# A change to a kernel

A Trainium2 kernel in raw Bass. Each change is traced through the code before it is run; then its result is given, and at the end why.

## The inputs

From the reference program:

~~~python
D_MODEL = 1024
BATCH = 1
SEQ = 1024
DEPTH = 1
HEAD_DIM = 64
BLOCK = 128
NEG_INF = -1e30
A_HEADS = 8
A_KV_HEADS = 2
A_WINDOW = 128
B_HEADS = 8
B_PATTERNS = ((128, 1), (512, 4), (2048, 16))
C_HEADS = 8
IDX_HEADS = 4
IDX_DIM = 64
TOPK_MAX = 256
D_HEADS = 8
N_BRANCH = 4
BRANCH_WIDTH = 8 * HEAD_DIM
N_ALIBI_HEADS = A_HEADS + B_HEADS + C_HEADS
D_FF = 2816
CONV_WIDTH = 3
LN_EPS = 1e-5
DEEPNORM_ALPHA = (2 * DEPTH) ** 0.25
DEEPNORM_BETA = (8 * DEPTH) ** -0.25
IN_SPLIT_SIZES = (
    A_HEADS * HEAD_DIM, A_KV_HEADS * HEAD_DIM, A_KV_HEADS * HEAD_DIM,
    B_HEADS * HEAD_DIM, B_HEADS * HEAD_DIM, B_HEADS * HEAD_DIM,
    C_HEADS * HEAD_DIM, HEAD_DIM, HEAD_DIM, IDX_HEADS * IDX_DIM, IDX_DIM, IDX_HEADS,
    D_HEADS * HEAD_DIM, D_HEADS * HEAD_DIM, D_HEADS * HEAD_DIM, D_HEADS,
)
IN_WIDTH = sum(IN_SPLIT_SIZES)
kernel_name = "hybrid_gated_parallel_mixer_deepnorm"
_drawn_inputs = setup_inputs
def setup_inputs(seed: int = 0) -> dict:
    key = jax.random.key(seed)
    ks = jax.random.split(key, 17)
    nrm = lambda k, shape, scale: jax.random.normal(k, shape, jnp.float32) * scale
    return {
        "x": nrm(ks[0], (BATCH, SEQ, D_MODEL), 1.0),
        "w_in": nrm(ks[1], (DEPTH, D_MODEL, IN_WIDTH), D_MODEL ** -0.5),
        "b_forget": jnp.linspace(1.0, 6.0, D_HEADS, dtype=jnp.float32)[None] + nrm(ks[2], (DEPTH, D_HEADS), 0.1),
        "sinks": nrm(ks[3], (DEPTH, A_HEADS), 0.5),
        "w_branch": nrm(ks[4], (DEPTH, N_BRANCH, BRANCH_WIDTH, D_MODEL), BRANCH_WIDTH ** -0.5),
        "w_gate": nrm(ks[5], (DEPTH, D_MODEL, N_BRANCH * D_MODEL), D_MODEL ** -0.5),
        "b_gate": nrm(ks[6], (DEPTH, N_BRANCH * D_MODEL), 0.1),
        "w_out": nrm(ks[7], (DEPTH, D_MODEL, D_MODEL), DEEPNORM_BETA * D_MODEL ** -0.5),
        "ln1_g": 1.0 + nrm(ks[8], (DEPTH, D_MODEL), 0.02),
        "ln1_b": nrm(ks[9], (DEPTH, D_MODEL), 0.02),
        "w_up": nrm(ks[10], (DEPTH, D_MODEL, D_FF), D_MODEL ** -0.5),
        "w_ffn_gate": nrm(ks[11], (DEPTH, D_MODEL, D_FF), D_MODEL ** -0.5),
        "conv_w": nrm(ks[12], (DEPTH, CONV_WIDTH, D_FF), CONV_WIDTH ** -0.5),
        "conv_b": nrm(ks[13], (DEPTH, D_FF), 0.02),
        "w_down": nrm(ks[14], (DEPTH, D_FF, D_MODEL), DEEPNORM_BETA * D_FF ** -0.5),
        "ln2_g": 1.0 + nrm(ks[15], (DEPTH, D_MODEL), 0.02),
        "ln2_b": nrm(ks[16], (DEPTH, D_MODEL), 0.02),
    }
def setup_inputs(seed=0):
    import zlib
    import numpy as np
    out = dict(_drawn_inputs(seed))
    spreads = {}
    factors = {'sinks': 6.62,
     'b_gate': 7.101,
     'ln1_g': 2.854,
     'ln1_b': 2.708,
     'conv_b': 8.0,
     'ln2_g': 2.863,
     'ln2_b': 2.858}
    for name, (base, spread) in spreads.items():
        noise = np.random.default_rng([zlib.crc32(name.encode()), seed]).standard_normal(out[name].shape)
        drawn = base * np.exp(spread * noise) if base else spread * noise
        out[name] = jnp.asarray(drawn.astype(out[name].dtype))
    for name, factor in factors.items():
        out[name] = (out[name] * factor).astype(out[name].dtype)
    return out
~~~

## The kernel

This version passes the check below. Parts that the changes do not touch are left out, as marked.

~~~python
import math
from contextlib import ExitStack
import numpy as np
import concourse.bass as bass
from concourse import mybir
F32 = mybir.dt.float32
F32R = mybir.dt.float32r
BF16 = mybir.dt.bfloat16
U32 = mybir.dt.uint32
U8 = mybir.dt.uint8
ALU = mybir.AluOpType
ACT = mybir.ActivationFunctionType
P = 128
D_MODEL = 1024
SEQ = 1024
NTOK = SEQ // P
NKT = D_MODEL // P
HALF = 512
HD = 64
HEADS = 8
IDX_HEADS = 4
TOPK = 256
# ... lines 23 to 28 stand in the diff
A, B, C, D = range(4)
SPLITS = (512, 128, 128, 512, 512, 512, 512, 64, 64, 256, 64, 4, 512, 512, 512, 8)
(AQ, AK, AV, BQ, BK, BV, CQ, CK, CV, IQ, IK, IW, DQ, DK, DV, DF) = np.cumsum((0,) + SPLITS[:-1]).tolist()
IN_WIDTH = sum(SPLITS)
Q_COL = {A: AQ, B: BQ, C: CQ, D: DQ}
# ... lines 34 to 36 left out
SLOPES = {A: SLOPE[0::3], B: SLOPE[1::3], C: SLOPE[2::3]}
SCALE = HD ** -0.5
DIST0 = SEQ - P
FIRST_TOPK = TOPK // P
SC_OFF = {}
# ... lines 42 to 46 left out
PT_SLOTS = 3
PROB_SLOTS = 4
TOPK_PARTS = 8
BRANCH_ORDER = (B, A, C, D)
# ... lines 51 to 55 left out
    def next(self, k=1):
        self.n += k
        return self.n
# ... lines 59 to 65 left out
def steps():
    out = [("x",), ("iq", 0), ("iq", 1), ("ik",), ("f",), ("scores",)]
    for nb, br in enumerate(BRANCH_ORDER):
# ... lines 69 to 72 left out
        if br == B:
            out += [("lncount",)]
        for pr in range(HEADS // 2):
            out += [("q", br, pr)]
            if br in (B, D):
# ... lines 78 to 84 stand in the diff
def build_layer(nc, x, w_in, b_forget, sinks, w_branch, w_gate, b_gate, w_out, ln1_g, ln1_b,
                w_up, w_ffn_gate, conv_w, conv_b, w_down, ln2_g, ln2_b, out):
    STEPS = steps()
    ctx = ExitStack()
    def sem(name):
        return ctx.enter_context(nc.semaphore(name))
    def sb(name, shape, dt=F32, scope=ctx):
        return scope.enter_context(nc.sbuf_tensor(name, shape, dt))
    with ctx:
        act_hi = sb("act_hi", [P, NKT, SEQ], F32R)
        act_lo = sb("act_lo", [P, NKT, SEQ], F32R)
        mid = sb("mid", [P, NKT, SEQ])
        w_raw = sb("w_raw", [P, 2, 1024])
        w_hi = sb("w_hi", [P, 2, 1024], F32R)
        w_lo = sb("w_lo", [P, 2, 1024], F32R)
# ... lines 100 to 103 left out
        stat = sb("stat", [P, 64])
        mixer = ExitStack()
        heads = sb("heads", [P, 8, SEQ], F32R, mixer)
        o_t = sb("o_t", [P, 4, SEQ], F32, mixer)
        score = sb("score", [P, SC_COLS], F32, mixer)
        prob = sb("prob", [P, PROB_SLOTS - 1, SEQ], F32, mixer)
        pt_hi = sb("pt_hi", [P, PT_SLOTS, HALF], F32R, mixer)
        pt_lo = sb("pt_lo", [P, PT_SLOTS, HALF], F32R, mixer)
        bias = sb("bias", [P, SEQ], F32, mixer)
        dist = sb("dist", [P, SEQ], F32, mixer)
# ... lines 114 to 119 left out
        forget = sb("forget", [P, 1], F32, mixer)
        sink = sb("sink", [P, HEADS], F32, mixer)
        sink_neg = sb("sink_neg", [P, HEADS], F32, mixer)
        mixer.close()
        ffn = ExitStack()
# ... lines 125 to 133 stand in the diff
        chunk = [chunk2[:, 0:HALF], chunk2[:, HALF:1024]]
        obank = [obank2[:, 0:HALF], obank2[:, HALF:1024]]
        c_dram = nc.dram_tensor("c_forget", [HEADS, SEQ], F32, kind="Internal").ap()
        x_loaded = [sem(f"x_loaded{k}") for k in range(4)]
        params_loaded = sem("params_loaded")
        consts_ready = sem("consts_ready")
        raw_loaded = [sem(f"raw_loaded{k}") for k in range(2)]
        hi_ready = sem("hi_ready")
        lo_ready = sem("lo_ready")
        down_used = sem("down_used")
        pair_full = sem("pair_full")
        pair_free = sem("pair_free")
        chunk_full = sem("chunk_full")
        chunk_free = sem("chunk_free")
        obank_full = sem("obank_full")
        obank_free = sem("obank_free")
# ... lines 150 to 157 left out
        vec_part = sem("vec_part")
# ... lines 159 to 162 left out
        xres_loaded = [sem(f"xres_loaded{k}") for k in range(2)]
        split_done = sem("split_done")
        ln_loaded = sem("ln_loaded")
        out_ready = sem("out_ready")
        out_stored = sem("out_stored")
        block = ctx.enter_context(nc.Block())
        count_junk = o_top[:, :].bitcast(U8).rearrange("p (s x) -> p s x", s=2)
        v_view = heads[:, 6:8, :].rearrange("p s x -> p (s x)").rearrange(
            "p (t h c) -> p t h c", h=2, c=P)
        v_view1 = heads[:, 6:8, :].rearrange("p s x -> p (s x)")[:, 0:NTOK * P].rearrange(
# ... lines 173 to 178 stand in the diff
            if k < PROB_SLOTS - 1:
                return prob[:, k, :]
# ... lines 181 to 220 stand in the diff
            splits, probs = Tally(), Tally()
            def next_pair():
                u = pairs.next() - 1
                if u >= 2:
                    pe.wait_ge(pair_free, u - 1)
                return pair[u % 2]
            def next_chunk():
                u = chunks.next() - 1
                if u >= 2:
                    pe.wait_ge(chunk_free, u - 1)
                return chunk[u % 2]
            def weights(kt, cols):
                g = ring.next() - 1
                pe.wait_ge(hi_ready, g + 1)
                pe.wait_ge(lo_ready, g + 1)
                return ring_view(w_hi, g, kt, cols), ring_view(w_lo, g, kt, cols)
            def project(x_hi, x_lo, kt=NKT, cols=P):
                for _ in project_parts(x_hi, x_lo, kt, cols):
                    pass
# ... lines 240 to 245 stand in the diff
                            last = nc.tensor.matmul(dst[0:cols, s:s + HALF], w[:, k, :], a[:, k, s:s + HALF],
                                                    start=(k == 0 and n == 0), stop=(k == kt - 1 and n == 2))
# ... lines 248 to 254 stand in the diff
                    for j in range(4):
                        last = nc.tensor.transpose(t[:, j * P:(j + 1) * P],
                                                   src[:, (4 * c + j) * P:(4 * c + j + 1) * P], ident[:])
                    last.then_inc(chunk_full, 1)
            def stacked_scores(q, k_hi, k_lo, n, mask_at=None):
                dst = next_pair()
                for s, m in pieces(n):
                    masked = mask_at is not None and s <= mask_at < s + m
                    nc.tensor.matmul(dst[:, s:s + m], q, k_hi[:, s:s + m], start=True, stop=False)
                    last = nc.tensor.matmul(dst[:, s:s + m], q, k_lo[:, s:s + m], start=False, stop=not masked)
                    if masked:
                        last = nc.tensor.matmul(dst[:, mask_at:mask_at + P], ident_b[:], causal_b[:],
                                                start=False, stop=True)
                last.then_inc(pair_full, 1)
            def attention(br, pr, filler):
# ... lines 270 to 322 left out
                for u in range(n_units + 2):
# ... lines 324 to 329 left out
                    if u == 2:
                        pe.wait_ge(chunk_free, chunk_base[0])
# ... lines 332 to 336 left out
            def filler_of(at):
                nxt = STEPS[at + 1]
                if nxt[0] == "q":
                    yield from project_parts(act_hi, act_lo)
                    early.add(at + 1)
                    if STEPS[at + 2][0] == "k":
                        yield from project_parts(act_hi, act_lo)
                        early.add(at + 2)
# ... lines 345 to 351 stand in the diff
                if kind == "x":
                    for t in range(NTOK):
                        if t % 2 == 0:
                            pe.wait_ge(x_loaded[t // 2], 16)
                        for c in range(2):
                            dst = next_chunk()
                            for j in range(4):
                                k = 4 * c + j
                                last = nc.tensor.transpose(dst[:, j * P:(j + 1) * P],
                                                           mid[:, t, k * P:(k + 1) * P], ident[:])
                            last.then_inc(chunk_full, 1)
                    pe.wait_ge(chunk_free, chunks.n)
# ... lines 364 to 368 left out
                elif kind in ("v", "ik", "kv_c"):
                    project(act_hi, act_lo)
                    if kind != "v" or step[1] == A:
                        pe.wait_ge(pair_free, pairs.n)
                        transpose_tokens(staged)
                elif kind == "scores":
                    pe.wait_ge(chunk_free, chunks.n)
                    pe.wait_ge(pair_free, pairs.n)
# ... lines 377 to 380 left out
                elif kind == "attn":
                    attention(step[1], step[2], filler_of(at))
                elif kind == "merge":
                    for dt in range(NKT):
                        if dt >= 1:
                            project(act_hi, act_lo)
# ... lines 387 to 405 stand in the diff
                                k = 4 * c + j
# ... lines 407 to 415 stand in the diff
                    banks = [pair[0], pair[1], chunk2, obank2]
                    for half in range(2):
                        for k in range(NFF):
                            hi, lo = weights(NKT, P)
                            hi = hi.rearrange("p k c -> p (k c)")
# ... lines 421 to 428 stand in the diff
                                        pe.wait_ge(pair_free, pairs.n - 1)
                                        pairs.next()
                                    elif t == 1:
                                        pe.wait_ge(pair_free, pairs.n - 1)
                                        pairs.next()
                                    elif t == 2:
                                        pe.wait_ge(chunk_free, chunks.n)
                                        chunks.next(2)
                                    else:
                                        pe.wait_ge(obank_free, obanks.n)
                                        obanks.next(2)
                                for s in (0, HALF):
                                    for m, (l, r) in enumerate(((hh, hi), (hh, lo), (hl, hi))):
                                        last = nc.tensor.matmul(banks[t][:, s:s + HALF], l[:, t * P:(t + 1) * P],
                                                                r[:, s:s + HALF], start=(k == 0 and m == 0),
                                                                stop=(k == NFF - 1 and m == 2))
                                    if k == NFF - 1 and t >= 2:
                                        last.then_inc((chunk_full, obank_full)[t - 2], 1)
                                if k == NFF - 1 and t < 2:
                                    last.then_inc(pair_full, 1)
# ... lines 449 to 454 left out
        def _(sp):
            ring, heads_loaded = Tally(), Tally()
            for k in range(4):
                sp.dma_start(mid[:, 2 * k:2 * k + 2, :],
                             x[0, 2 * k * P:(2 * k + 2) * P, :].rearrange("(t p) d -> p t d", p=P)
                             ).then_inc(x_loaded[k], 16)
            sp.dma_start(forget[HD:HD + HEADS, :], b_forget[0].rearrange("(h a) -> h a", a=1)).then_inc(params_loaded, 16)
            sp.dma_start(sink[:, :], sinks[0].partition_broadcast(P)).then_inc(params_loaded, 16)
# ... lines 463 to 469 left out
            def forget_bias(h):
                if h == 0:
                    sp.wait_ge(c_stored, 16)
                sp.wait_ge(bias_used, h + 1)
# ... lines 474 to 480 stand in the diff
                    sp.dma_start(ring_view(w_raw, g, kt, cols), dram).then_inc(raw_loaded[g % 2], 16)
# ... lines 482 to 487 stand in the diff
            sp.wait_ge(out_stored, 16 * NTOK)
        @block.scalar
        def _(act):
            ring, pairs, chunks, obanks, pts, mine = Tally(), Tally(), Tally(), Tally(), Tally(), Tally()
            vparts = Tally()
# ... lines 493 to 505 stand in the diff
            def pair_in():
                u = pairs.next() - 1
                act.wait_ge(pair_full, u + 1)
                return pair[u % 2]
            def chunk_in():
                c = chunks.next() - 1
                act.wait_ge(chunk_full, c + 1)
# ... lines 513 to 518 stand in the diff
                    h, e, i, k0, n = units[u]
                    act.wait_ge(pair_free, pairs.next())
                    last = nc.scalar.activation(prob_slot(br, u)[:, 0:n], prob_slot(br, u)[:, 0:n], ACT.Exp,
                                                bias=stat[:, u % 4:u % 4 + 1], scale=-1.0,
                                                accum_out=stat[:, 4 + u % 4:5 + u % 4])
                    if br == A:
                        last = nc.scalar.activation(stat[:, 8 + u % 4:9 + u % 4], sink[:, h:h + 1], ACT.Exp,
                                                    bias=stat[:, u % 4:u % 4 + 1])
                    last.then_inc(exp_done, 1)
                def pt(u):
                    h, e, i, k0, n = units[u]
                    for s, m in pieces(n):
                        t = chunk_in()
                        c = pts.next() - 1
                        if c >= PT_SLOTS:
                            what, value = pt_released[c - PT_SLOTS]
                            act.wait_ge({"pv": pv_used, "bank": obank_full}[what], value)
# ... lines 536 to 561 left out
            for step in STEPS:
# ... lines 563 to 608 left out
                elif kind == "scores":
                    act.wait_ge(c_ready, 1)
                    act.dma_start(c_dram, prob[HD:HD + HEADS, 0, :]).then_inc(c_stored, 16)
                    n_s = 0
                    for i in range(FIRST_TOPK, NTOK):
                        n = (i + 1) * P
                        for h in range(IDX_HEADS):
# ... lines 616 to 618 left out
                            else:
                                act.wait_ge(pair_free, pairs.n - 2)
# ... lines 621 to 624 left out
                elif kind == "osplit":
                    for k in range(4):
                        act.wait_ge(obank_free, obanks.n)
                        part(o_hi[:, k, :], o_t[:, k, :])
# ... lines 629 to 669 stand in the diff
                        src = pair_in()
                        ahead()
                        if ft >= 1:
                            act.wait_ge(pair_free, pairs.n - 1)
                        part(conv_s[:, :], src[:, :], ACT.Identity, scale=convw[:, 2, ft:ft + 1],
                             bias=convb[:, ft:ft + 1])
                        act.wait_ge(pair_free, pairs.n)
# ... lines 677 to 714 stand in the diff
                                        base=0, pattern=[[-1, P]], channel_multiplier=1))
            own(nc.gpsimd.tensor_copy(ident_b[:], ident[:]))
            own(nc.gpsimd.memset(causal_neg[:], 0.0))
            own(nc.gpsimd.affine_select(out=causal_neg[:], in_=causal_neg[:], compare_op=ALU.is_ge, fill=-HUGE,
# ... lines 719 to 729 left out
            nc.gpsimd.tensor_scalar(sink_neg[:], sink[:], -1.0, None, ALU.mult).then_inc(consts_ready, 1)
# ... lines 731 to 744 left out
        def _(dve):
            pairs, chunks, obanks, parts, own_steps = Tally(), Tally(), Tally(), Tally(), Tally()
            pts, exps_done, cb = Tally(), Tally(), Tally()
            def own(ins):
                ins.then_inc(vec_step, 1)
                dve.wait_ge(vec_step, own_steps.next())
            def pair_in():
                u = pairs.next() - 1
                dve.wait_ge(pair_full, u + 1)
                return pair[u % 2]
            def chunk_in():
                c = chunks.next() - 1
                dve.wait_ge(chunk_full, c + 1)
                return chunk[c % 2]
            def act_wrote():
                dve.wait_ge(act_part, parts.next())
# ... lines 761 to 901 left out
            def v_lo():
                for c in range(2):
                    t = chunk_in().rearrange("p (t h c) -> p t h c", h=2, c=HD)
                    b = slice(4 * c, 4 * c + 4)
                    lo_part(v_view[:, b, :, HD:P], t, v_view[:, b, :, 0:HD]).then_inc(chunk_free, 1)
            def lo_part(dst, src, hi, waits=1):
# ... lines 908 to 924 stand in the diff
            def topk_parts(parts):
                if obanks.n:
                    dve.wait_ge(obank_free, obanks.n)
                for _ in range(parts):
# ... lines 929 to 931 left out
            for step in STEPS:
# ... lines 933 to 994 left out
                elif kind == "scores":
                    for i in range(FIRST_TOPK, NTOK):
                        n = (i + 1) * P
                        s = score[:, SC_OFF[i]:SC_OFF[i] + n]
                        for h in range(IDX_HEADS):
# ... lines 1000 to 1007 left out
                            ins.then_inc(pair_free, 1)
                            dve.wait_ge(pair_free, pairs.n)
# ... lines 1010 to 1014 left out
                elif kind == "osplit":
                    for k in range(4):
                        last = lo_part(o_lo[:, k, :], o_t[:, k, :], o_hi[:, k, :])
                    last.then_inc(split_done, 1)
                elif kind == "merge":
                    for dt in range(NKT):
                        gate = prob[:, dt % 2, :]
                        pairs.next()
# ... lines 1023 to 1028 stand in the diff
                        else:
# ... lines 1030 to 1066 stand in the diff
                        src = pair_in()
                        act_wrote()
                        for back in (1, 2):
                            ins = nc.vector.scalar_tensor_tensor(
                                conv_s[:, back:SEQ], src[:, 0:SEQ - back],
                                convw[:, NCONV - 1 - back, ft:ft + 1], conv_s[:, back:SEQ], ALU.mult, ALU.add)
                            if back == 1:
                                own(ins)
                        ins.then_inc(pair_free, 1)
                        src = pair_in()
# ... lines 1077 to 1107 stand in the diff
    for step in steps():
        if step[0] != "attn":
            continue
        for h, e, i, k0, n in units_of(step[1], step[2]):
            for s, m in pieces(n):
# ... lines 1113 to 1121 left out
def kernel(**inputs):
# ... lines 1123 to 1126 left out
    for name in _INS:
        a = np.ascontiguousarray(inputs[name])
        arrays[f"in_{name}"] = a
        args.append(nc.dram_tensor(f"in_{name}", a.shape, mybir.dt.from_np(a.dtype), kind="ExternalInput").ap())
    args.append(nc.dram_tensor("layer_out", (1, SEQ, D_MODEL), F32, kind="ExternalOutput").ap())
# ... lines 1132 to 1134 left out
~~~

## The check

Each version is built for the chip and then run in the instruction-level simulator with its race detector on. The run must end, and the outputs must be finite and agree with the reference within bounds. A version can fail by a data race, a semaphore race, a deadlock, NaN or inf, wrong values, a read of memory that it has not written, or a refusal by the build. The simulator fills memory that was never written with NaN and refuses most reads of bytes that still belong to an earlier tile.

## Change 1, to the kernel above

~~~diff
--- before.py
+++ after.py
@@ -23,6 +23,7 @@
 D_FF = 2816
 NFF = D_FF // P
 NCONV = 3
+H_SLOTS = 8
 LN_EPS = 1e-5
 ALPHA = 2.0 ** 0.25
 HUGE = 1e30
@@ -78,7 +79,7 @@
                 out += [("k", br, pr), ("v", br, pr)]
             out += [("attn", br, pr)]
         out += [("osplit", br), ("merge", br, nb == 0)]
-    out += [("msplit",), ("outproj",), ("ln1",), ("up",), ("down",)]
+    out += [("outproj",), ("up",), ("down",)]
     return out
 def pieces(n, size=HALF):
     return [(s, min(size, n - s)) for s in range(0, n, size)]
@@ -125,9 +126,14 @@
         h_t = sb("h_t", [P, NFF, SEQ], F32, ffn)
         conv_s = sb("conv_s", [P, SEQ], F32, ffn)
         gelu_s = sb("gelu_s", [P, SEQ], F32, ffn)
+        h_hi = sb("h_hi", [P, H_SLOTS, HALF], F32R, ffn)
+        h_lo = sb("h_lo", [P, H_SLOTS, HALF], F32R, ffn)
         ffn.close()
-        ln1_gb = o_t[:, 0:2, :]
-        ln2_g_s, ln2_b_s = conv_s, gelu_s
+        between = ExitStack()
+        wo_late = sb("wo_late", [P, 2, 4, D_MODEL], F32R, between)
+        wo_early = sb("wo_early", [P, 2, 4, D_MODEL], F32R, between)
+        between.close()
+        ln_g, ln_b = bias, dist
         pair = [ctx.enter_context(nc.psum_tensor(f"pair{k}", [P, 1024], F32)) for k in range(2)]
         chunk2 = ctx.enter_context(nc.psum_tensor("chunk2", [P, 1024], F32))
         obank2 = ctx.enter_context(nc.psum_tensor("obank2", [P, 1024], F32))
@@ -173,6 +179,7 @@
             "p (t c) -> p t c", c=P)
         staged = prob[:, 2, :]
         o_hi, o_lo = heads[:, 0:4, :], heads[:, 4:8, :]
+        ring_list = []
         tile_released = []
         def prob_slot(br, u):
             k = u % PROB_SLOTS
@@ -181,40 +188,51 @@
             return {A: bias[:, HALF:SEQ], B: mid[:, 4, :], C: bias[:, :], D: score[:, 0:SEQ]}[br]
         def w_tile(src, c0, cols, kt=NKT):
             return src.rearrange("(k p) c -> p k c", p=P)[:, 0:kt, c0:c0 + cols]
+        def wo_source(k):
+            return (w_out[0, k * P:(k + 1) * P, :].rearrange("p (k c) -> p k c", k=NKT), NKT, P, k)
+        def wo_tile(part, k):
+            return wo_early[:, part, k, :] if k < 4 else wo_late[:, part, k - 4, :]
         def ring_sources(step):
             kind = step[0]
             win = w_in[0]
             if kind == "iq":
-                return [(w_tile(win, IQ + P * step[1], P), NKT, P)]
+                return [(w_tile(win, IQ + P * step[1], P), NKT, P, None)]
             if kind == "ik":
-                return [(w_tile(win, IK, P), NKT, P)]
+                return [(w_tile(win, IK, P), NKT, P, None)]
             if kind == "f":
-                return [(w_tile(win, DF - HD, HD + HEADS), NKT, HD + HEADS)]
+                return [(w_tile(win, DF - HD, HD + HEADS), NKT, HD + HEADS, None)]
             if kind == "kv_c":
-                return [(w_tile(win, CK, P), NKT, P)]
+                return [(w_tile(win, CK, P), NKT, P, None)]
             if kind in ("q", "k", "v"):
                 col = {"q": Q_COL, "k": K_COL, "v": V_COL}[kind][step[1]]
-                return [(w_tile(win, col + P * step[2], P), NKT, P)]
+                return [(w_tile(win, col + P * step[2], P), NKT, P, None)]
             if kind == "merge":
                 br, res = step[1], []
                 for dt in range(NKT):
-                    res.append((w_tile(w_gate[0], br * D_MODEL + dt * P, P), NKT, P))
-                    res.append((w_tile(w_branch[0, br], dt * P, P, 4), 4, P))
+                    res.append((w_tile(w_gate[0], br * D_MODEL + dt * P, P), NKT, P, None))
+                    res.append((w_tile(w_branch[0, br], dt * P, P, 4), 4, P, None))
+                    if br == D and 3 <= dt < NKT - 1:
+                        res.append(wo_source(dt - 3))
                 return res
             if kind == "outproj":
-                return [(w_tile(w_out[0], dt * P, P), NKT, P) for dt in range(NKT)]
+                return [wo_source(k) for k in range(4, NKT)]
             if kind == "up":
                 res = []
                 for ft in range(NFF):
-                    res.append((w_tile(w_up[0], ft * P, P), NKT, P))
-                    res.append((w_tile(w_ffn_gate[0], ft * P, P), NKT, P))
+                    res.append((w_tile(w_up[0], ft * P, P), NKT, P, None))
+                    res.append((w_tile(w_ffn_gate[0], ft * P, P), NKT, P, None))
                 return res
             if kind == "down":
-                return [(w_down[0, k * P:(k + 1) * P, :].rearrange("p (k c) -> p k c", k=NKT), NKT, P)
+                return [(w_down[0, k * P:(k + 1) * P, :].rearrange("p (k c) -> p k c", k=NKT), NKT, P, None)
                         for _half in range(2) for k in range(NFF)]
             return []
         def ring_view(buf, g, kt, cols):
             return buf[:, g % 2, 0:kt * cols].rearrange("p (k c) -> p k c", c=cols)
+        for step in STEPS:
+            ring_list += [source[1:] for source in ring_sources(step)]
+        def split_into(part, g):
+            kt, cols, k_out = ring_list[g]
+            return (w_hi, w_lo)[part][:, g % 2, 0:kt * cols] if k_out is None else wo_tile(part, k_out)
         @block.tensor
         def _(pe):
             ring, pairs, chunks, obanks, pvs = Tally(), Tally(), Tally(), Tally(), Tally()
@@ -240,6 +258,7 @@
             def project_parts(x_hi, x_lo, kt=NKT, cols=P):
                 hi, lo = weights(kt, cols)
                 dst = next_pair()
+                use = pairs.n
                 for s in range(0, SEQ, HALF):
                     for k in range(kt):
                         for n, (w, a) in enumerate(((hi, x_hi), (hi, x_lo), (lo, x_hi))):
@@ -248,7 +267,7 @@
                         if k % 2 == 1 and (s == 0 or k < kt - 1):
                             yield
                 last.then_inc(pair_full, 1)
-                tile_released.append((pair_full, pairs.n))
+                tile_released.append((pair_full, use))
             def transpose_tokens(src):
                 for c in range(2):
                     t = next_chunk()
@@ -345,7 +364,10 @@
                 else:
                     yield from project_parts(act_hi, act_lo)
                     early.add(at + 2)
-            early = set()
+            def skip_wo_tile():
+                tile_released.append(tile_released[-2])
+                wo_ready.append(ring.next())
+            early, wo_ready = set(), []
             pe.wait_ge(consts_ready, 1)
             for at, step in enumerate(STEPS):
                 kind = step[0]
@@ -387,19 +409,13 @@
                         if dt == 0:
                             pe.wait_ge(split_done, splits.next())
                         project(o_hi, o_lo, kt=4)
-                elif kind == "msplit":
-                    pe.wait_ge(split_done, splits.next())
+                        if step[1] == D and 3 <= dt < NKT - 1:
+                            skip_wo_tile()
                 elif kind == "outproj":
-                    for dt in range(NKT):
-                        project(act_hi, act_lo)
-                        if dt >= 1:
-                            pe.wait_ge(pair_free, pairs.n - 1)
-                            transpose_tokens(prob[:, (dt - 1) % 2, :])
-                    pe.wait_ge(pair_free, pairs.n)
-                    transpose_tokens(prob[:, (NKT - 1) % 2, :])
-                elif kind == "ln1":
-                    for t in range(NTOK):
-                        pe.wait_ge(split_done, splits.next())
+                    for _k in range(4, NKT):
+                        skip_wo_tile()
+                    def transpose_x1(t):
+                        pe.wait_ge(split_done, merged + NKT + t + 1)
                         for c in range(2):
                             dst = next_chunk()
                             for j in range(4):
@@ -407,9 +423,35 @@
                                 last = nc.tensor.transpose(dst[:, j * P:(j + 1) * P],
                                                            mid[:, t, k * P:(k + 1) * P], ident[:])
                             last.then_inc(chunk_full, 1)
+                    merged = splits.n
+                    for t in range(NTOK):
+                        dst = next_pair()
+                        for k in range(NKT):
+                            if t == 0:
+                                pe.wait_ge(split_done, merged + k + 1)
+                                pe.wait_ge(hi_ready, wo_ready[k])
+                                pe.wait_ge(lo_ready, wo_ready[k])
+                            for m, (a, w) in enumerate(((act_hi, 0), (act_hi, 1), (act_lo, 0))):
+                                for s in (0, HALF):
+                                    last = nc.tensor.matmul(dst[:, s:s + HALF], a[:, k, t * P:(t + 1) * P],
+                                                            wo_tile(w, k)[:, s:s + HALF],
+                                                            start=(k == 0 and m == 0), stop=(k == NKT - 1 and m == 2))
+                        last.then_inc(pair_full, 1)
+                        if t >= 1:
+                            transpose_x1(t - 1)
+                    first = [project_parts(act_hi, act_lo) for _ in range(2)]
+                    pe.wait_ge(chunk_free, chunks.n - 6)
+                    for tile in first:
+                        for _part in range(NKT // 2):
+                            next(tile)
+                    transpose_x1(NTOK - 1)
                     pe.wait_ge(chunk_free, chunks.n)
+                    for tile in first:
+                        for _part in tile:
+                            pass
+                    splits.next(2 * NKT)
                 elif kind == "up":
-                    for _ft in range(NFF):
+                    for _ft in range(1, NFF):
                         project(act_hi, act_lo)
                         project(act_hi, act_lo)
                 elif kind == "down":
@@ -421,8 +463,8 @@
                             lo = lo.rearrange("p k c -> p (k c)")
                             n = half * NFF + k
                             pe.wait_ge(split_done, splits.next())
-                            hh = act_hi[:, n % 2, 0:HALF]
-                            hl = act_lo[:, n % 2, 0:HALF]
+                            hh = h_hi[:, n % H_SLOTS, :]
+                            hl = h_lo[:, n % H_SLOTS, :]
                             for t in range(4):
                                 if k == 0:
                                     if t == 0:
@@ -474,7 +516,7 @@
                 sp.dma_start((bias, dist)[h % 2][:, :], c_dram[h].partition_broadcast(P)
                              ).then_inc(c_bias[h % 2], 16)
             for step in STEPS:
-                for dram, kt, cols in ring_sources(step):
+                for dram, kt, cols, _k in ring_sources(step):
                     g = ring.next() - 1
                     if g >= 2:
                         sp.wait_ge(lo_ready, g - 1)
@@ -482,6 +524,12 @@
                 if step[0] == "attn" and step[1] == D:
                     for e in range(2):
                         forget_bias(2 * step[2] + e)
+                if step[0] == "outproj":
+                    for k in range(4):
+                        sp.wait_ge(split_done, len(BRANCH_ORDER) + 2 * k + 2)
+                        sp.dma_start(mid[:, 2 * k:2 * k + 2, :],
+                                     x[0, 2 * k * P:(2 * k + 2) * P, :].rearrange("(t p) d -> p t d", p=P)
+                                     ).then_inc(x_loaded[k], 16)
             for t in range(NTOK):
                 sp.wait_ge(out_ready, t + 1)
                 sp.dma_start(out[0, t * P:(t + 1) * P, :], mid[:, t, :]).then_inc(out_stored, 16)
@@ -493,13 +541,15 @@
             def split_weights(n=1):
                 for _ in range(n):
                     g = ring.next() - 1
-                    kt, cols = ring_list[g]
+                    kt, cols, k_out = ring_list[g]
                     act.wait_ge(raw_loaded[g % 2], 16 * (g // 2 + 1))
-                    if g >= 2:
+                    if k_out is not None:
+                        if k_out == 4:
+                            act.wait_ge(*tile_released[g - 1])
+                    elif g >= 2:
                         act.wait_ge(*tile_released[g - 2])
-                    nc.scalar.activation(w_hi[:, g % 2, 0:kt * cols], w_raw[:, g % 2, 0:kt * cols],
+                    nc.scalar.activation(split_into(0, g), w_raw[:, g % 2, 0:kt * cols],
                                          ACT.Copy).then_inc(hi_ready, 1)
-            ring_list = [(kt, cols) for s in STEPS for _, kt, cols in ring_sources(s)]
             def ahead():
                 if ring.n < len(ring_list):
                     split_weights()
@@ -513,6 +563,18 @@
                 return chunk[c % 2]
             def part(dst, src, func=ACT.Copy, **kw):
                 nc.scalar.activation(dst, src, func, **kw).then_inc(act_part, 1)
+            def layer_norm(t):
+                st = stat[:, 16 + 24 * (t % 2):40 + 24 * (t % 2)]
+                act.wait_ge(vec_part, vparts.next())
+                part(st[:, 4:5], st[:, 3:4], ACT.Sqrt)
+                act.wait_ge(vec_part, vparts.next())
+                part(mid[:, t, :], mid[:, t, :], ACT.Identity, scale=st[:, 2:3], bias=st[:, 5:6])
+            def split_h(n):
+                half, k = n // NFF, n % NFF
+                if n >= H_SLOTS:
+                    act.wait_ge(*tile_released[down0 + n - H_SLOTS])
+                part(h_hi[:, n % H_SLOTS, :], h_t[:, k, half * HALF:(half + 1) * HALF])
+            down0 = len(ring_list) - 2 * NFF
             def attention(br, pr):
                 units = units_of(br, pr)
                 def exps(u):
@@ -629,41 +691,40 @@
                 elif kind == "merge":
                     for dt in range(NKT):
                         src = pair_in()
-                        ahead()
+                        last = step[1] == D and dt == NKT - 1
+                        if not last:
+                            ahead()
                         if dt >= 2:
                             act.wait_ge(pair_free, pairs.n - 3)
                         part(prob[:, dt % 2, :], src[:, :], ACT.Sigmoid,
                              bias=gate_bias[:, step[1] * NKT + dt:step[1] * NKT + dt + 1])
                         pairs.next()
-                        ahead()
-                elif kind == "msplit":
+                        if not last:
+                            ahead()
+                        if step[1] == D and dt == 0:
+                            act.wait_ge(split_done, len(BRANCH_ORDER))
+                            act.dma_start(ln_g[:, :], ln1_g[0].partition_broadcast(P)).then_inc(ln_loaded, 16)
+                            act.dma_start(ln_b[:, :], ln1_b[0].partition_broadcast(P)).then_inc(ln_loaded, 16)
+                        if step[1] == D and 3 <= dt < NKT - 1:
+                            ahead()
+                elif kind == "outproj":
                     for k in range(NKT):
-                        act.wait_ge(pair_free, pairs.n)
+                        act.wait_ge(pair_free, pairs.n - (k < NKT - 1))
                         part(act_hi[:, k, :], mid[:, k, :])
-                elif kind == "outproj":
-                    act.wait_ge(split_done, len(BRANCH_ORDER) + 1)
-                    act.dma_start(ln1_gb[:, 0, :], ln1_g[0].partition_broadcast(P)).then_inc(ln_loaded, 16)
-                    act.dma_start(ln1_gb[:, 1, :], ln1_b[0].partition_broadcast(P)).then_inc(ln_loaded, 16)
-                    for dt in range(NKT):
-                        if dt >= 2:
-                            act.wait_ge(chunk_free, chunks.n - 2)
-                        act.dma_start((bias, dist)[dt % 2][:, :].rearrange("p (t c) -> p t c", c=P),
-                                      x[0, :, dt * P:(dt + 1) * P].rearrange("(t p) c -> p t c", p=P)
-                                      ).then_inc(xres_loaded[dt % 2], 16)
-                        pairs.next()
-                        chunks.next(2)
-                        ahead()
-                elif kind == "ln1":
+                        if k >= 4:
+                            ahead()
+                    ahead()
+                    ahead()
                     def x1_hi(t):
                         for c in range(2):
                             src = chunk_in()
                             part(act_hi[:, 4 * c:4 * c + 4, t * P:(t + 1) * P],
                                  src.rearrange("p (k t) -> p k t", k=4))
                     for t in range(NTOK):
-                        act.wait_ge(vec_part, vparts.next())
-                        part(stat[:, 20:21], stat[:, 19:20], ACT.Sqrt)
+                        pairs.next()
                         if t >= 1:
                             x1_hi(t - 1)
+                        layer_norm(t)
                     x1_hi(NTOK - 1)
                 elif kind == "up":
                     for ft in range(NFF):
@@ -677,38 +738,34 @@
                         part(gelu_s[:, :], conv_s[:, :], ACT.Gelu_apprx_tanh)
                         pairs.next()
                         ahead()
+                        if ft == 0:
+                            act.wait_ge(split_done, len(BRANCH_ORDER) + 2 * NKT)
+                            act.dma_start(ln_g[:, :], ln2_g[0].partition_broadcast(P)).then_inc(ln_loaded, 16)
+                            act.dma_start(ln_b[:, :], ln2_b[0].partition_broadcast(P)).then_inc(ln_loaded, 16)
+                        if ft >= NFF - H_SLOTS:
+                            split_h(ft - NFF + H_SLOTS)
                 elif kind == "down":
-                    for half in range(2):
-                        for k in range(NFF):
-                            n = half * NFF + k
-                            if n >= 2:
-                                act.wait_ge(*tile_released[down0 + n - 2])
-                            else:
-                                act.wait_ge(pair_free, pairs.n)
-                            if n == 0:
-                                act.dma_start(ln2_g_s[:, :], ln2_g[0].partition_broadcast(P)).then_inc(ln_loaded, 16)
-                                act.dma_start(ln2_b_s[:, :], ln2_b[0].partition_broadcast(P)).then_inc(ln_loaded, 16)
-                            part(act_hi[:, n % 2, 0:HALF], h_t[:, k, half * HALF:(half + 1) * HALF])
-                            ahead()
-                        for t in range(4):
-                            act.wait_ge(vec_part, vparts.next())
-                            part(stat[:, 20:21], stat[:, 19:20], ACT.Sqrt)
-                if kind == "up":
-                    down0 = len(ring_list) - 2 * NFF
+                    for n in range(2 * NFF):
+                        ahead()
+                        if n + H_SLOTS < 2 * NFF:
+                            split_h(n + H_SLOTS)
+                        if NFF <= n < NFF + 4:
+                            layer_norm(n - NFF)
+                    for t in range(4, NTOK):
+                        layer_norm(t)
         @block.gpsimd
         def _(pool):
             ring, probs, steps_ = Tally(), Tally(), Tally()
-            ring_list = [(kt, cols) for s in STEPS for _, kt, cols in ring_sources(s)]
             def own(ins):
                 ins.then_inc(pool_step, 1)
                 pool.wait_ge(pool_step, steps_.next())
             def split_weights(n=1):
                 for _ in range(n):
                     g = ring.next() - 1
-                    kt, cols = ring_list[g]
+                    kt, cols, _k = ring_list[g]
                     pool.wait_ge(hi_ready, g + 1)
-                    nc.gpsimd.tensor_tensor(w_lo[:, g % 2, 0:kt * cols], w_raw[:, g % 2, 0:kt * cols],
-                                            w_hi[:, g % 2, 0:kt * cols].bitcast(F32),
+                    nc.gpsimd.tensor_tensor(split_into(1, g), w_raw[:, g % 2, 0:kt * cols],
+                                            split_into(0, g).bitcast(F32),
                                             ALU.subtract).then_inc(lo_ready, 1)
             own(nc.gpsimd.memset(ident[:], 0.0))
             own(nc.gpsimd.affine_select(out=ident[:], in_=ident[:], compare_op=ALU.not_equal, fill=1.0,
@@ -908,17 +965,24 @@
                 for _ in range(waits):
                     act_wrote()
                 return nc.vector.tensor_tensor(dst, src, hi.bitcast(F32), ALU.subtract)
-            def layer_norm(t, g, b):
+            def layer_norm(t):
                 z = mid[:, t, :]
-                own(nc.vector.bn_stats(stat[:, 24:30], z[:, 0:HALF]))
-                own(nc.vector.bn_stats(stat[:, 30:36], z[:, HALF:SEQ]))
-                own(nc.vector.bn_aggr(stat[:, 16:18], stat[:, 24:36]))
-                nc.vector.tensor_scalar(stat[:, 19:20], stat[:, 17:18], LN_EPS, None, ALU.add).then_inc(vec_part, 1)
+                st = stat[:, 16 + 24 * (t % 2):40 + 24 * (t % 2)]
+                own(nc.vector.bn_stats(st[:, 8:14], z[:, 0:HALF]))
+                own(nc.vector.bn_stats(st[:, 14:20], z[:, HALF:SEQ]))
+                own(nc.vector.bn_aggr(st[:, 0:2], st[:, 8:20]))
+                nc.vector.tensor_scalar(st[:, 3:4], st[:, 1:2], LN_EPS, None, ALU.add).then_inc(vec_part, 1)
                 act_wrote()
-                own(nc.vector.reciprocal(stat[:, 18:19], stat[:, 20:21]))
-                own(nc.vector.tensor_scalar(z, z, stat[:, 16:17], stat[:, 18:19], ALU.subtract, ALU.mult))
-                own(nc.vector.tensor_tensor(z, z, g, ALU.mult))
-                return nc.vector.tensor_tensor(z, z, b, ALU.add)
+                own(nc.vector.reciprocal(st[:, 2:3], st[:, 4:5]))
+                nc.vector.scalar_tensor_tensor(st[:, 5:6], st[:, 0:1], -1.0, st[:, 2:3],
+                                               ALU.mult, ALU.mult).then_inc(vec_part, 1)
+                act_wrote()
+                own(nc.vector.tensor_tensor(z, z, ln_g[:, :], ALU.mult))
+                return nc.vector.tensor_tensor(z, z, ln_b[:, :], ALU.add)
+            def split_h(n):
+                half, k = n // NFF, n % NFF
+                lo_part(h_lo[:, n % H_SLOTS, :], h_t[:, k, half * HALF:(half + 1) * HALF],
+                        h_hi[:, n % H_SLOTS, :]).then_inc(split_done, 1)
             def topk_all():
                 yield from topk_search()
                 yield from topk_distances()
@@ -1023,6 +1087,9 @@
                         topk_parts(TOPK_PARTS)
                         act_wrote()
                         nc.vector.memset(stat[:, 63:64], 0.0).then_inc(pair_free, 1)
+                        if step[1] == D and dt == NKT - 1:
+                            for k in range(4):
+                                lo_part(act_lo[:, k, :], mid[:, k, :], act_hi[:, k, :]).then_inc(split_done, 1)
                         src = pair_in()
                         if step[2]:
                             nc.vector.tensor_tensor(mid[:, dt, :], src[:, :], gate, ALU.mult).then_inc(pair_free, 1)
@@ -1030,37 +1097,25 @@
                             own(nc.vector.tensor_tensor(gate, src[:, :], gate, ALU.mult))
                             nc.vector.tensor_tensor(mid[:, dt, :], mid[:, dt, :], gate, ALU.add
                                                     ).then_inc(pair_free, 1)
-                elif kind == "msplit":
-                    for k in range(NKT):
-                        last = lo_part(act_lo[:, k, :], mid[:, k, :], act_hi[:, k, :])
-                    last.then_inc(split_done, 1)
                 elif kind == "outproj":
-                    def residual(dt):
-                        xr = (bias, dist)[dt % 2][:, :].rearrange("p (t c) -> p t c", c=P)
-                        dve.wait_ge(xres_loaded[dt % 2], 16 * (dt // 2 + 1))
-                        for c in range(2):
-                            t = chunk_in().rearrange("p (t c) -> p t c", c=P)
-                            b = slice(4 * c, 4 * c + 4)
-                            nc.vector.scalar_tensor_tensor(mid[:, b, dt * P:(dt + 1) * P], xr[:, b, :], ALPHA, t,
-                                                           ALU.mult, ALU.add).then_inc(chunk_free, 1)
-                    for dt in range(NKT):
-                        src = pair_in()
-                        nc.vector.tensor_copy(prob[:, dt % 2, :], src[:, :]).then_inc(pair_free, 1)
-                        if dt >= 1:
-                            residual(dt - 1)
-                    residual(NKT - 1)
-                elif kind == "ln1":
-                    dve.wait_ge(ln_loaded, 32)
+                    for k in range(4, NKT):
+                        lo_part(act_lo[:, k, :], mid[:, k, :], act_hi[:, k, :]).then_inc(split_done, 1)
                     def split_x1(t):
                         for c in range(2):
                             src = chunk_in()
                             k = slice(4 * c, 4 * c + 4)
                             lo_part(act_lo[:, k, t * P:(t + 1) * P], src.rearrange("p (k t) -> p k t", k=4),
                                     act_hi[:, k, t * P:(t + 1) * P]).then_inc(chunk_free, 1)
+                    dve.wait_ge(ln_loaded, 32)
                     for t in range(NTOK):
-                        layer_norm(t, ln1_gb[:, 0, :], ln1_gb[:, 1, :]).then_inc(split_done, 1)
+                        src = pair_in()
+                        dve.wait_ge(x_loaded[t // 2], 32)
+                        nc.vector.scalar_tensor_tensor(mid[:, t, :], mid[:, t, :], ALPHA, src[:, :],
+                                                       ALU.mult, ALU.add).then_inc(pair_free, 1)
                         if t >= 1:
                             split_x1(t - 1)
+                        dve.wait_ge(pair_free, pairs.n)
+                        layer_norm(t).then_inc(split_done, 1)
                     split_x1(NTOK - 1)
                 elif kind == "up":
                     for ft in range(NFF):
@@ -1077,31 +1132,35 @@
                         act_wrote()
                         nc.vector.tensor_tensor(h_t[:, ft, :], src[:, :], gelu_s[:, :], ALU.mult
                                                 ).then_inc(pair_free, 1)
+                        if ft >= NFF - H_SLOTS:
+                            split_h(ft - NFF + H_SLOTS)
                 elif kind == "down":
                     banks = [pair[0], pair[1], chunk2, obank2]
-                    for half in range(2):
-                        for k in range(NFF):
-                            n = half * NFF + k
-                            lo_part(act_lo[:, n % 2, 0:HALF], h_t[:, k, half * HALF:(half + 1) * HALF],
-                                    act_hi[:, n % 2, 0:HALF]).then_inc(split_done, 1)
-                        for t in range(4):
-                            z = mid[:, 4 * half + t, :]
-                            if t < 2:
-                                dve.wait_ge(pair_full, pairs.next())
-                                full, free, k = pair_full, pair_free, 1
-                            elif t == 2:
-                                dve.wait_ge(chunk_full, chunks.next(2))
-                                free, k = chunk_free, 2
-                            else:
-                                dve.wait_ge(obank_full, obanks.next(2))
-                                free, k = obank_free, 2
-                            nc.vector.scalar_tensor_tensor(z, z, ALPHA, banks[t][:, :], ALU.mult, ALU.add
-                                                           ).then_inc(free, k)
-                            dve.wait_ge(free, (pairs, pairs, chunks, obanks)[t].n)
-                        if half == 0:
-                            dve.wait_ge(ln_loaded, 64)
-                        for t in range(4):
-                            layer_norm(4 * half + t, ln2_g_s[:, :], ln2_b_s[:, :]).then_inc(out_ready, 1)
+                    def residual(t):
+                        if t % 4 < 2:
+                            dve.wait_ge(pair_full, pairs.next())
+                            free, k = pair_free, 1
+                        elif t % 4 == 2:
+                            dve.wait_ge(chunk_full, chunks.next(2))
+                            free, k = chunk_free, 2
+                        else:
+                            dve.wait_ge(obank_full, obanks.next(2))
+                            free, k = obank_free, 2
+                        nc.vector.scalar_tensor_tensor(mid[:, t, :], mid[:, t, :], ALPHA, banks[t % 4][:, :],
+                                                       ALU.mult, ALU.add).then_inc(free, k)
+                        dve.wait_ge(free, (pairs, pairs, chunks, obanks)[t % 4].n)
+                    dve.wait_ge(ln_loaded, 64)
+                    for n in range(2 * NFF):
+                        if n == NFF:
+                            for t in range(4):
+                                residual(t)
+                        if n + H_SLOTS < 2 * NFF:
+                            split_h(n + H_SLOTS)
+                        if NFF <= n < NFF + 4:
+                            layer_norm(n - NFF).then_inc(out_ready, 1)
+                    for t in range(4, NTOK):
+                        residual(t)
+                        layer_norm(t).then_inc(out_ready, 1)
 def released_chunks():
     out = []
     pv = banks = 0
~~~

### Trace

1. Hunks in order.
 - `H_SLOTS = 8` is a new constant.
 - `steps()` drops `msplit`, `ln1`.
 - SBUF: `h_hi`, `h_lo` join the `ffn` scope; a third scope `between` holds `wo_late`, `wo_early`; `ln_g, ln_b = bias, dist` replace `ln1_gb` and `ln2_*_s`.
 - `ring_sources` gains a fourth field. Rows of `w_out` enter the ring in D's merge (dt 3..6) and in `outproj`; `split_into` sends their split to `wo_tile`.
 - PE: `use = pairs.n` is captured; `skip_wo_tile`; `outproj` produces token-major output, with the transposes of x1 and the first two `up` tiles woven in; `down` reads `h_hi`, `h_lo`.
 - SP: x is reloaded into `mid` on `x_loaded[k]`.
 - ACT: `split_weights`, `layer_norm`, `split_h`, the merge tail, LN parameter loads.
 - Pool: `split_into`.
 - DVE: `layer_norm`, `split_h`, merge tail, `outproj`, `up`, `down`.

2. Space of the permanent scope, in bytes per partition. F32R is 4 bytes, since `hi.bitcast(F32)` keeps the shape. `act_hi`, `act_lo` and `mid` are [P, 8, 1024]: 3 × 32768 = 98304. `w_raw`, `w_hi` and `w_lo` are [P, 2, 1024]: 3 × 8192 = 24576. The sum is 122880, plus `stat` at 256 and the tensors of lines 100 to 103, which are left out and can only add. All of these sit in `ctx` and stay allocated throughout.

3. Space of `mixer` as a calibration of the limit. `heads` 32768, `o_t` 16384, `score` SC_COLS × 4, `prob` 12288, `pt_hi` and `pt_lo` 6144 each, `bias` and `dist` 4096 each. SC_COLS is left out, but `SC_OFF[i] + n` for i from 2 to 7 with n = (i+1)·128 suggests 128 × 33 = 4224 columns, or 16896 bytes. The sum is 98816, which with 122880 gives 221696, before the omitted small tensors. This passed, so the builder's limit is at least about that much; it is close under 224 KiB = 229376.

4. Space of `ffn` after the change. `h_t` is [P, 22, 1024]: 90112, as D_FF / P = 2816 / 128 = 22. `conv_s` and `gelu_s` are 4096 each. The two new tensors are [P, 8, 512] at 4 bytes: 16384 each. The sum is 90112 + 8192 + 32768 = 131072. Before the change it was 98304, giving 221184 with the permanent part, in line with the mixer. Now it is 122880 + 131072 = 253952 bytes, or 248 KiB.

5. Does anything shrink to pay for it? `mixer.close()` comes before `ffn`, so the mixer's bytes are already handed back; `ffn.close()` comes after `h_lo`. No permanent tensor is removed by the diff. The Trainium skill's SBUF page gives trn2 224 KiB active per partition, and calls the space above it an unbacked hole in the 256 KiB address stride. 253952 exceeds 229376 by 24576 bytes before any omitted tensor is counted. The allocation of `h_hi` reaches 237568 and already misses by 8192. `h_lo` cannot fit either. The total is well past the limit, so the omitted lines cannot rescue it.

6. `between` holds `wo_late` 32768 and `wo_early` 32768, 65536 in all, which fits. Given reuse from the scope's start, `wo_late` lies over `heads` and `wo_early` over `o_t` and the first 16384 bytes of `score`; `prob` begins at 66048 on the inferred SC_COLS, past 65536. Does an early write hit a live reader? D's writes of `wo_early` come from merge dt 3 on, after attention and `osplit`. `wo_late` covers `o_hi` and `o_lo`, and its first write waits `if k_out == 4: act.wait_ge(*tile_released[g - 1])`, the entry of the last `project(o_hi, o_lo, kt=4)`. That closes it.

7. `ln_g, ln_b = bias, dist`: with stack reuse, `bias` sits at 90624..94720 and `dist` at 94720..98816 of the scope. In `ffn`, `conv_s` would sit at 90112..94208, `gelu_s` at 94208..98304 and `h_hi` from 98304. ACT loads `ln2_g` into `ln_g` in `up` at ft = 0 and DVE reads it in `down`, while `part(conv_s[:, :], ...)` and `part(gelu_s[:, :], ...)` write each ft. On that placement the LN2 parameters would be overwritten, and the DMA would be unordered with those writes. This is a second fault, but it needs a built kernel to show.

8. The ring. D's merge yields gate and branch tiles, plus a w_out tile after dt 3, 4, 5, 6. PE's `skip_wo_tile` follows the branch project of the same dt, so indices agree. It appends `tile_released[-2]`. Take a w_out tile g: a later tile g+2 reuses the w slot of parity g, last used by g−2, and `tile_released[g]` equals the entry of g−2. That is the right release. For the four w_out tiles in a row in `outproj` the copied entries alternate, which keeps this property. SP waits `lo_ready >= g - 1` for `w_raw`, which also suits w_out tiles.

9. ACT's split count: D's merge does two `ahead()` per dt except the last, and one more at dt 3..6, so 14 + 4 = 18. In `outproj` it adds four for k ≥ 4 and two more. D's merge has 16 + 4 = 20 tiles and `outproj` 4. Starting two ahead, 2 + 18 = 20 at the end of merge, then 26 covers the first two `up` tiles. The count closes.

10. `split_done`: four from `osplit`, eight from the `act_lo` splits, eight from `layer_norm`, giving 20. ACT's wait for `len(BRANCH_ORDER) + 2 * NKT` = 20 matches, and `splits.next(2 * NKT)` moves PE from 4 to 20. SP waits 6, 8, 10, 12 before reloading `mid` pairs, which is after the lo split of both. Closed.

11. LN: ACT reads `st[:, 2:3]` after the second `vec_part` and writes `mid` through `Identity`; DVE meets it with `act_wrote()`. `scalar_tensor_tensor` has SBUF operands and an immediate −1.0, which is legal. The reciprocal is covered by `own`. Closed.

12. Weighing. Synchronisation in the printed lines mostly holds. The overlap of step 7 would spoil values or race on a run. The space overflow of steps 2 to 5 is met first, while tensors are being allocated, on every schedule: 248 KiB are asked of a partition with 224 KiB. The forecast is a refusal by the build at `h_hi` or `h_lo`.

Verdict before the run: the build refuses it (chance of passing: 4 in 100).

### Result

The version was refused by the build.

~~~text
AssertionError: ran out of SBUF while allocating tensor h_hi (dt.float32r[128, 8, 512]); need 16384B, have 5728B (base=223616, top=229344)
  line 1191, in kernel: build_layer(nc, *args)
  line 129, in build_layer: h_hi = sb("h_hi", [P, H_SLOTS, HALF], F32R, ffn)
  line 93, in sb: return scope.enter_context(nc.sbuf_tensor(name, shape, dt))
~~~

## Trying a fix

Steps 4 and 5 found it: `h_hi` needs 16384B, 5728B remain below top=229344, and `h_lo` needs as much again. `act_hi` and `act_lo` are dead after `up`, so views supply eight slots. Step 7's likely overlap is mended too: LN2 moves to `conv_s` and `gelu_s`.

~~~diff
--- before.py
+++ after.py
@@ -127,6 +127,5 @@
         conv_s = sb("conv_s", [P, SEQ], F32, ffn)
         gelu_s = sb("gelu_s", [P, SEQ], F32, ffn)
-        h_hi = sb("h_hi", [P, H_SLOTS, HALF], F32R, ffn)
-        h_lo = sb("h_lo", [P, H_SLOTS, HALF], F32R, ffn)
+        h_hi, h_lo = act_hi[:, 0:H_SLOTS, 0:HALF], act_lo[:, 0:H_SLOTS, 0:HALF]
         ffn.close()
         between = ExitStack()
@@ -739,11 +738,10 @@
                         pairs.next()
                         ahead()
-                        if ft == 0:
-                            act.wait_ge(split_done, len(BRANCH_ORDER) + 2 * NKT)
-                            act.dma_start(ln_g[:, :], ln2_g[0].partition_broadcast(P)).then_inc(ln_loaded, 16)
-                            act.dma_start(ln_b[:, :], ln2_b[0].partition_broadcast(P)).then_inc(ln_loaded, 16)
-                        if ft >= NFF - H_SLOTS:
-                            split_h(ft - NFF + H_SLOTS)
                 elif kind == "down":
+                    act.wait_ge(pair_free, pairs.n)
+                    act.dma_start(conv_s[:, :], ln2_g[0].partition_broadcast(P)).then_inc(ln_loaded, 16)
+                    act.dma_start(gelu_s[:, :], ln2_b[0].partition_broadcast(P)).then_inc(ln_loaded, 16)
+                    for n in range(H_SLOTS):
+                        split_h(n)
                     for n in range(2 * NFF):
                         ahead()
@@ -966,5 +964,5 @@
                     act_wrote()
                 return nc.vector.tensor_tensor(dst, src, hi.bitcast(F32), ALU.subtract)
-            def layer_norm(t):
+            def layer_norm(t, g=ln_g, b=ln_b):
                 z = mid[:, t, :]
                 st = stat[:, 16 + 24 * (t % 2):40 + 24 * (t % 2)]
@@ -978,6 +976,6 @@
                                                ALU.mult, ALU.mult).then_inc(vec_part, 1)
                 act_wrote()
-                own(nc.vector.tensor_tensor(z, z, ln_g[:, :], ALU.mult))
-                return nc.vector.tensor_tensor(z, z, ln_b[:, :], ALU.add)
+                own(nc.vector.tensor_tensor(z, z, g[:, :], ALU.mult))
+                return nc.vector.tensor_tensor(z, z, b[:, :], ALU.add)
             def split_h(n):
                 half, k = n // NFF, n % NFF
@@ -1133,6 +1131,4 @@
                         nc.vector.tensor_tensor(h_t[:, ft, :], src[:, :], gelu_s[:, :], ALU.mult
                                                 ).then_inc(pair_free, 1)
-                        if ft >= NFF - H_SLOTS:
-                            split_h(ft - NFF + H_SLOTS)
                 elif kind == "down":
                     banks = [pair[0], pair[1], chunk2, obank2]
@@ -1151,4 +1147,6 @@
                         dve.wait_ge(free, (pairs, pairs, chunks, obanks)[t % 4].n)
                     dve.wait_ge(ln_loaded, 64)
+                    for n in range(H_SLOTS):
+                        split_h(n)
                     for n in range(2 * NFF):
                         if n == NFF:
@@ -1158,8 +1156,8 @@
                             split_h(n + H_SLOTS)
                         if NFF <= n < NFF + 4:
-                            layer_norm(n - NFF).then_inc(out_ready, 1)
+                            layer_norm(n - NFF, conv_s, gelu_s).then_inc(out_ready, 1)
                     for t in range(4, NTOK):
                         residual(t)
-                        layer_norm(t).then_inc(out_ready, 1)
+                        layer_norm(t, conv_s, gelu_s).then_inc(out_ready, 1)
 def released_chunks():
     out = []
~~~

The `ffn` scope ends at 223616 again. ACT waits for the last `pair_free` of `up`, so PE has left `act_hi` and `act_lo` and DVE has left `conv_s` and `gelu_s`. ACT and DVE both make eight splits before `down`'s loop, keeping `act_part` and `split_done` counts paired. The risk is a hidden second fault in the new `outproj`, or in left-out lines about `stat` and `down_used`; the printed counts close, so passing is likelier. Chance of passing: 77 in 100.

The patched version passed the check.

The run confirms that the patched version fits in SBUF and agrees with the reference; it was not run on a chip. The patch cures the shortage and keeps eight slots, but gives up the overlap of the first eight splits with `up`. The LN2 move was not tested alone, so step 7's overlap, which rests on the left-out SC_COLS, stays likely and unproven.

## Why change 1 failed

Scopes that are open together must fit below the builder's top: this comes from the message and from the order of the `sb` calls. The Trainium skill's SBUF page gives 229376 active bytes and about 208 KiB usable after descriptor scratch; the message's top is 32 bytes under the first and well above the second. Before the change `ffn` held only `h_t`, `conv_s` and `gelu_s`, and `down` split into slots of `act_hi` and `act_lo`.

On a chip. The build refuses this version, so no program exists and nothing reaches a chip.

The trace in hindsight. The forecast was right. Steps 4 and 5 decided it.

False numbers: step 4, "Now it is 122880 + 131072 = 253952 bytes", leaves out `stat`, the unprinted tensors and any reserve below them; the message's base less the 98304 bytes of the old `ffn` leaves 125312, so the end is 125312 + 131072 = 256384. For the same reason its "giving 221184 with the permanent part" should be 223616. Step 5, "reaches 237568 and already misses by 8192": it reaches 240000 and misses by 10656. Step 12's "248 KiB" is about 250.4.

Step 3 inferred SC_COLS, step 7's placement rests on that, and step 9's two-tile lead rests on left-out lines. The patched version keeps `ln_g, ln_b = bias, dist` for LN1, so its pass does not show whether these share bytes with `conv_s` and `gelu_s`; it only takes LN2 out of them.

The refusal settles only space. The pass of the patched version bears out the closed counts of steps 8 to 11, except ACT's wait for 20 in step 10, which the patch removed with the LN2 load in `up`.

When a change adds SBUF tensors to one scope of a kernel whose scopes share space, add every tensor open at that point and the descriptor scratch, unprinted ones as a lower bound, and compare with the builder's top; if the repair aliases a permanent buffer instead, check that its last readers are waited for.
